# Filler matmuls around three-step norm tails, and a four-half interleaved projection at the start of the dense FFN and of the shared keys

A Trainium2 kernel in Tile, reviewed for correctness before it was run.

## The reference

~~~python
import jax, jax.numpy as jnp
from jax import lax
import numpy as np
D_MODEL = 1024
BATCH = 1
SEQ = 256
DEPTH = 2
CHUNK = 64
N_A = DEPTH // 2
N_B = DEPTH - N_A
RET_HEADS = 4
RET_QK_DIM = D_MODEL // RET_HEADS
RET_V_DIM = 2 * D_MODEL // RET_HEADS
ROPE_BASE = 10000.0
FOX_HEADS = 16
FOX_HEAD_DIM = D_MODEL // FOX_HEADS
Q_BLOCK = 128
FORGET_BIAS = 3.0
D_FF = 2816
N_EXPERTS = 8
TOP_K = 2
D_FF_EXPERT = 3584
N_DENSE = (DEPTH + 1) // 2
N_MOE = DEPTH // 2
EPS = 1e-6
kernel_name = "yoco_retention_fox_moe_trunk"
def rmsnorm(x, g):
    xf = x.astype(jnp.float32)
    y = xf * lax.rsqrt(jnp.mean(xf * xf, axis=-1, keepdims=True) + EPS)
    return (y * g.astype(jnp.float32)).astype(x.dtype)
def modulate(h, shift, scale):
    return h * (1.0 + scale[:, None, :]) + shift[:, None, :]
def rotary(x, pos):
    d = x.shape[-1]
    inv = 1.0 / (ROPE_BASE ** (jnp.arange(0, d, 2, dtype=jnp.float32) / d))
    ang = pos.astype(jnp.float32)[:, None] * inv[None, :]
    cos = jnp.cos(ang)[None, :, None, :]
    sin = jnp.sin(ang)[None, :, None, :]
    x1 = x[..., : d // 2].astype(jnp.float32)
    x2 = x[..., d // 2:].astype(jnp.float32)
    return jnp.concatenate([x1 * cos - x2 * sin, x2 * cos + x1 * sin], axis=-1).astype(x.dtype)
def retention(h, w_in, w_o):
    B, S, D = h.shape
    nc = S // CHUNK
    proj = h @ w_in
    q, k, v, g = jnp.split(proj, [D, 2 * D, 4 * D], axis=-1)
    pos = jnp.arange(S)
    q = rotary(q.reshape(B, S, RET_HEADS, RET_QK_DIM), pos)
    k = rotary(k.reshape(B, S, RET_HEADS, RET_QK_DIM), pos) * (RET_QK_DIM ** -0.5)
    v = v.reshape(B, S, RET_HEADS, RET_V_DIM)
    def to_chunks(t):
        return t.reshape(B, nc, CHUNK, RET_HEADS, -1).transpose(1, 0, 3, 2, 4).astype(jnp.float32)
    log_g = jnp.log(1.0 - 2.0 ** (-5.0 - jnp.arange(RET_HEADS, dtype=jnp.float32)))
    idx = jnp.arange(CHUNK, dtype=jnp.float32)
    intra_decay = jnp.exp(log_g[:, None, None] * jnp.abs(idx[:, None] - idx[None, :]))
    q_decay = jnp.exp(log_g[:, None] * (idx[None, :] + 1.0))[None, :, :, None]
    k_decay = jnp.exp(log_g[:, None] * (CHUNK - 1.0 - idx[None, :]))[None, :, :, None]
    chunk_decay = jnp.exp(log_g * CHUNK)[None, :, None, None]
    def step(state, qkv):
        qc, kc, vc = qkv
        scores = jnp.einsum('bhnd,bhmd->bhnm', qc, kc) * intra_decay
        o = (jnp.einsum('bhnm,bhmv->bhnv', scores, vc)
             + jnp.einsum('bhnd,bhdv->bhnv', qc, state) * q_decay)
        state = state * chunk_decay + jnp.einsum('bhmd,bhmv->bhdv', kc * k_decay, vc)
        return state, o
    state0 = jnp.zeros((B, RET_HEADS, RET_QK_DIM, RET_V_DIM), jnp.float32)
    _, o = lax.scan(step, state0, (to_chunks(q), to_chunks(k), to_chunks(v)))
    o = o.transpose(1, 0, 3, 2, 4).reshape(B, S, RET_HEADS, RET_V_DIM)
    mu = jnp.mean(o, axis=-1, keepdims=True)
    var = jnp.mean(jnp.square(o - mu), axis=-1, keepdims=True)
    y = ((o - mu) * lax.rsqrt(var + EPS)).reshape(B, S, 2 * D).astype(h.dtype)
    return (jax.nn.silu(g) * y) @ w_o
def fox_shared_kv(hn, w_kv, w_f, b_f):
    B, S, D = hn.shape
    k, v = jnp.split(hn @ w_kv, 2, axis=-1)
    k = k.reshape(B, S, FOX_HEADS, FOX_HEAD_DIM).transpose(0, 2, 1, 3)
    v = v.reshape(B, S, FOX_HEADS, FOX_HEAD_DIM).transpose(0, 2, 1, 3)
    log_f = jax.nn.log_sigmoid((hn @ w_f).astype(jnp.float32) + b_f.astype(jnp.float32))
    F = jnp.cumsum(log_f, axis=1).transpose(0, 2, 1)
    return k, v, F
def forgetting_attention(hn, w_qg, w_o, k, v, F):
    B, S, D = hn.shape
    nb = S // Q_BLOCK
    q, g = jnp.split(hn @ w_qg, 2, axis=-1)
    qb_all = q.reshape(B, nb, Q_BLOCK, FOX_HEADS, FOX_HEAD_DIM).transpose(1, 0, 3, 2, 4)
    Fq_all = F.reshape(B, FOX_HEADS, nb, Q_BLOCK).transpose(2, 0, 1, 3)
    key_pos = jnp.arange(S)
    scale = FOX_HEAD_DIM ** -0.5
    def block(args):
        qb, Fqb, i = args
        q_pos = i * Q_BLOCK + jnp.arange(Q_BLOCK)
        s = (jnp.einsum('bhqd,bhkd->bhqk', qb, k).astype(jnp.float32) * scale
             + (Fqb[..., :, None] - F[:, :, None, :]))
        s = jnp.where(key_pos[None, :] <= q_pos[:, None], s, -jnp.inf)
        p = jax.nn.softmax(s, axis=-1)
        return jnp.einsum('bhqk,bhkd->bhqd', p.astype(v.dtype), v)
    o = lax.map(block, (qb_all, Fq_all, jnp.arange(nb)))
    o = o.transpose(1, 0, 3, 2, 4).reshape(B, S, D)
    return (o * jax.nn.sigmoid(g)) @ w_o
def swiglu(h, w_gate, w_up, w_down):
    return (jax.nn.silu(h @ w_gate) * (h @ w_up)) @ w_down
def moe_swiglu(h, w_router, b_router, w_gate, w_up, w_down):
    logits = (h @ w_router).astype(jnp.float32) + b_router.astype(jnp.float32)
    top_val, top_idx = lax.top_k(logits, TOP_K)
    top_w = jax.nn.softmax(top_val, axis=-1)
    gates = jnp.sum(jax.nn.one_hot(top_idx, N_EXPERTS, dtype=jnp.float32) * top_w[..., None], axis=-2)
    gates = gates.astype(h.dtype)
    out = jnp.zeros_like(h)
    for e in range(N_EXPERTS):
        out = out + gates[..., e:e + 1] * swiglu(h, w_gate[e], w_up[e], w_down[e])
    return out
def setup_inputs(seed: int = 0) -> dict:
    key = jax.random.key(seed)
    ks = jax.random.split(key, 32)
    D = D_MODEL
    f32 = jnp.float32
    def nrm(k, shape):
        return jax.random.normal(k, shape, f32)
    def w(k, shape, fan_in, scale=1.0):
        return nrm(k, shape) * (scale * fan_in ** -0.5)
    return {
        "x": nrm(ks[0], (BATCH, SEQ, D)),
        "c": nrm(ks[1], (BATCH, D)),
        "ada_w": w(ks[2], (DEPTH, D, 6 * D), D, 0.5),
        "ada_b": 0.02 * nrm(ks[3], (DEPTH, 6 * D)),
        "norm_g": 1.0 + 0.01 * nrm(ks[4], (DEPTH, 2, D)),
        "ret_w_in": w(ks[5], (N_A, D, 6 * D), D),
        "ret_w_o": w(ks[6], (N_A, 2 * D, D), 2 * D),
        "kv_ada_w": w(ks[7], (D, 2 * D), D, 0.5),
        "kv_ada_b": 0.02 * nrm(ks[8], (2 * D,)),
        "kv_norm_g": 1.0 + 0.01 * nrm(ks[9], (D,)),
        "fox_w_kv": w(ks[10], (D, 2 * D), D),
        "fox_w_f": w(ks[11], (D, FOX_HEADS), D),
        "fox_b_f": FORGET_BIAS + 0.1 * nrm(ks[12], (FOX_HEADS,)),
        "fox_w_qg": w(ks[13], (N_B, D, 2 * D), D),
        "fox_w_o": w(ks[14], (N_B, D, D), D),
        "ffn_w_gate": w(ks[15], (N_DENSE, D, D_FF), D),
        "ffn_w_up": w(ks[16], (N_DENSE, D, D_FF), D),
        "ffn_w_down": w(ks[17], (N_DENSE, D_FF, D), D_FF),
        "router_w": w(ks[18], (N_MOE, D, N_EXPERTS), D),
        "router_b": 0.01 * nrm(ks[19], (N_MOE, N_EXPERTS)),
        "moe_w_gate": w(ks[20], (N_MOE, N_EXPERTS, D, D_FF_EXPERT), D),
        "moe_w_up": w(ks[21], (N_MOE, N_EXPERTS, D, D_FF_EXPERT), D),
        "moe_w_down": w(ks[22], (N_MOE, N_EXPERTS, D_FF_EXPERT, D), D_FF_EXPERT),
        "final_ada_w": w(ks[23], (D, 2 * D), D, 0.5),
        "final_ada_b": 0.02 * nrm(ks[24], (2 * D,)),
        "final_norm_g": 1.0 + 0.01 * nrm(ks[25], (D,)),
    }
def reference(x, c, ada_w, ada_b, norm_g, ret_w_in, ret_w_o, kv_ada_w, kv_ada_b, kv_norm_g,
              fox_w_kv, fox_w_f, fox_b_f, fox_w_qg, fox_w_o, ffn_w_gate, ffn_w_up, ffn_w_down,
              router_w, router_b, moe_w_gate, moe_w_up, moe_w_down, final_ada_w, final_ada_b,
              final_norm_g):
    c_act = jax.nn.silu(c)
    h = x
    shared = None
    for l in range(DEPTH):
        sh1, sc1, g1, sh2, sc2, g2 = jnp.split(c_act @ ada_w[l] + ada_b[l], 6, axis=-1)
        if l == N_A:
            kv_sh, kv_sc = jnp.split(c_act @ kv_ada_w + kv_ada_b, 2, axis=-1)
            hn_kv = modulate(rmsnorm(h, kv_norm_g), kv_sh, kv_sc)
            shared = fox_shared_kv(hn_kv, fox_w_kv, fox_w_f, fox_b_f)
        a = modulate(rmsnorm(h, norm_g[l, 0]), sh1, sc1)
        if l < N_A:
            mix = retention(a, ret_w_in[l], ret_w_o[l])
        else:
            j = l - N_A
            mix = forgetting_attention(a, fox_w_qg[j], fox_w_o[j], shared[0], shared[1], shared[2])
        h = h + g1[:, None, :] * mix
        m = modulate(rmsnorm(h, norm_g[l, 1]), sh2, sc2)
        if l % 2 == 0:
            i = l // 2
            ff = swiglu(m, ffn_w_gate[i], ffn_w_up[i], ffn_w_down[i])
        else:
            i = l // 2
            ff = moe_swiglu(m, router_w[i], router_b[i], moe_w_gate[i], moe_w_up[i], moe_w_down[i])
        h = h + g2[:, None, :] * ff
    f_sh, f_sc = jnp.split(c_act @ final_ada_w + final_ada_b, 2, axis=-1)
    return modulate(rmsnorm(h, final_norm_g), f_sh, f_sc)
_drawn_inputs = setup_inputs
def setup_inputs(seed=0):
    import zlib
    import numpy as np
    out = dict(_drawn_inputs(seed))
    spreads = {}
    factors = {'norm_g': 4.051,
     'kv_ada_b': 7.619,
     'kv_norm_g': 8.0,
     'fox_w_f': 3.667,
     'fox_b_f': 8.0,
     'router_b': 4.41,
     'final_norm_g': 34.59,
     'final_ada_b': 2.995}
    for name, (base, spread) in spreads.items():
        noise = np.random.default_rng([zlib.crc32(name.encode()), seed]).standard_normal(out[name].shape)
        drawn = base * np.exp(spread * noise) if base else spread * noise
        out[name] = __import__('jax').numpy.asarray(drawn.astype(out[name].dtype))
    for name, factor in factors.items():
        out[name] = (out[name] * factor).astype(out[name].dtype)
    return out
~~~

## The kernel before

This version passed the check below.

Parts that the change does not touch are left out, as marked.

~~~python
from contextlib import ExitStack
from functools import partial
import numpy as np
import concourse.bass as bass
import concourse.tile as tile
from concourse import mybir
from concourse._compat import with_exitstack
F32 = mybir.dt.float32
F32R = mybir.dt.float32r
I32 = mybir.dt.int32
AF = mybir.ActivationFunctionType
OP = mybir.AluOpType
AX = mybir.AxisListType
PSUM = bass.MemoryType.PSUM
D, S, KT, TT = 1024, 256, 8, 2
EPS = 1e-6
RH, CHUNK = 4, 64
FH = 16
DFF, NE, DFE = 2816, 8, 3584
NEG = -1e30
def constants():
    f = np.float32
# ... lines 23 to 41 left out
def trunk(ctx: ExitStack, tc: tile.TileContext, x, c, ada_w, ada_b, norm_g, ret_w_in, ret_w_o,
# ... lines 43 to 47 left out
    def pool(name, bufs=1, **kw):
        return tc.tile_pool(name=name, bufs=bufs, reuse_waits="tile", **kw)
# ... lines 50 to 52 left out
    BANKS = {"mm": 4, "at": 4}
    def bank(shape, name="pm", tag="mm"):
        return ps.tile(shape, F32, tag=tag, bufs=BANKS[tag], name=name)
# ... lines 56 to 60 left out
    class Ring:
# ... lines 62 to 68 left out
        def slots(self, phase):
            return (self.more if phase is not None and phase == self.phase else []) + self.base
        def tile(self, shape, phase=None):
            slots = self.slots(phase)
            i = self.n % sum(k for _, k in slots)
            self.n += 1
            for p, k in slots:
                if i < k:
                    return p.tile(shape, self.dtype, tag=self.tag, bufs=k, name=self.tag)
                i -= k
    NR, NW = 4, 6
    rawr, hir, lor = Ring("raw", F32, NR), Ring("whi", F32R, NW), Ring("wlo", F32R, NW)
    class Stream:
# ... lines 82 to 84 left out
        def load(self, upto):
            while self.loaded < min(upto, len(self.items)):
                it = self.items[self.loaded]
                raw = rawr.tile(it["shape"], it.get("phase"))
# ... lines 89 to 91 left out
        def step(self, later):
# ... lines 93 to 103 left out
            if it["by"] == "n":
                part, hs = raw[:, :, i * n // 2:(i + 1) * n // 2], [128, k, n // 2]
            else:
                part, hs = raw[:, i * k // 2:(i + 1) * k // 2, :], [128, k // 2, n]
            hi = hir.tile(hs, it["phase"])
            act.copy(hi, part)
            lo = lor.tile(hs, it["phase"])
            later.append(partial(vec.tensor_tensor, lo, part, hi.bitcast(F32), op=OP.subtract))
# ... lines 112 to 115 left out
        def done(self):
            del self.raws[self.used]
            self.used += 1
        def fill(self, spare, steps):
            later = []
            while self.used < len(self.items) and steps > 0:
                it = self.items[self.used]
                if "use" not in it and len(self.made) >= hir.size(it["phase"]) - spare:
                    break
                self.step(later)
                steps -= 1
            return later
        def half(self, steps=3):
            while not self.made:
                self.start()
            w = self.made.pop(0)
            later = self.fill(self.spare, steps)
            tick()
            for f in later:
                f()
            return w
        def start(self):
            later = []
            self.step(later)
            for f in later:
                f()
    stream = Stream()
    side, queue = [], []
    def tick():
        for g in side[::-1]:
            if next(g, "end") == "end":
# ... lines 147 to 151 left out
    def flush():
        while side or queue:
            tick()
    def split(hi, lo, src):
        act.copy(hi, src)
        vec.tensor_tensor(lo, src, hi.bitcast(F32), op=OP.subtract)
    p1 = ctx.enter_context(ExitStack())
# ... lines 159 to 162 left out
    ctx.enter_context(rpool("edge")).tile([128, 120], F32, name="edge")
    xin_pool = ctx.enter_context(ExitStack())
    xp = xin_pool.enter_context(rpool("xp"))
    crow = xp.tile([8, 128], F32, name="crow")
    nc.sync.dma_start(crow, c.rearrange("b (k p) -> (b k) p", p=128))
    cm = keep.tile([128, 904], F32, name="cm")
    nc.sync.dma_start(cm[:, :256], misc[:, :256])
    ident, ones, tri, stri, iota = (cm[:, i * 128:(i + 1) * 128] for i in range(5))
    fmask, prio = cm[:, 640:896], cm[:, 896:904]
    xt = xp.tile([128, TT, D], F32, name="xt")
    nc.sync.dma_start(xt, x.rearrange("b (t p) d -> p (b t) d", p=128))
    invd = keep.tile([128, 1], F32, name="invd")
    vec.memset(invd, 1.0 / D)
    epsc = keep.tile([128, 1], F32, name="epsc")
    keep.tile([128, 24], F32, name="keeppad")
    vec.memset(epsc, EPS)
    csil = keep.tile([128, KT], F32, name="csil")
    vcol = keep.tile([128, 152], F32, name="vcol")
    ng = lambda i: vcol[:, 112 + i * 8:120 + i * 8]
    kvg = vcol[:, 144:152]
    hT = np1.tile([128, KT, S], F32, name="hT")
    wf = np1.tile([128, KT, FH], F32, name="wf")
    bf = np1.tile([128, FH], F32, name="bf")
    rw = np1.tile([128, KT, 32], F32, name="rw")
    rb_ = np1.tile([128, 1], F32, name="rb_")
    fold = np1.tile([128, NE], F32, name="fold")
    cols, rowp, early_rows = {}, [], []
    def ada_add(acc, raw, kt, kt0=0):
        if kt == kt0:
            vec.tensor_scalar(acc, raw[:, kt % 2, :], csil[:, kt:kt + 1], None, op0=OP.mult)
        else:
            vec.scalar_tensor_tensor(acc, raw[:, kt % 2, :], csil[:, kt:kt + 1], acc, op0=OP.mult, op1=OP.add)
    def ada_acc():
        return np1.tile([128, D], F32, tag="adaacc", bufs=4, name="adaacc")
    def ada_col(acc, key, bias):
# ... lines 198 to 202 left out
        t = keep.tile([128, 8], F32, name=f"ada_{key}")
# ... lines 204 to 209 left out
    def ada_row(acc, key, off, plus, times):
        t = keep.tile([128, D], F32, name=key)
        off_t = rowp[0].tile([128, D], F32, tag="rowb", name="rowb")
# ... lines 213 to 220 left out
        if times is not None:
            g = rowp[0].tile([128, D], F32, tag="rowb", name="rowg")
# ... lines 223 to 250 left out
    ADA = ("sh1", "sc1", "g1", "sh2", "sc2", "g2")
# ... lines 252 to 254 left out
    kept = []
    def gap():
        if kept:
            g = kept.pop(0)
# ... lines 259 to 262 left out
            kept.clear()
    def ada_items(src, offset, pitch, finish, keep_back=False, rows=False):
        hold = {}
        def use(raw, kt):
# ... lines 267 to 280 left out
        return [dict(src=rearr(src, offset + s * 256 * pitch, pitch, 2, D), shape=[128, 2, D],
                     use=lambda raw, k, s=s: use(raw, 2 * s + k)) for s in range(4)]
    def ada_cols(l, name, keep_back=False):
        src, off, pitch, bias = ada_src(l, name)
        return ada_items(src, off, pitch, lambda acc: ada_col(acc, f"{name}_{l}", bias), keep_back)
    def kv_cols(i, key, keep_back=False):
        return ada_items(kv_ada_w, i * D, 2 * D,
                         lambda acc: ada_col(acc, key, vcol[:, 96 + i * 8:104 + i * 8]), keep_back)
    def rows(src, off, pitch, key, bias, plus, times):
        return ada_items(src, off, pitch, lambda acc: ada_row(acc, key, bias, plus, times), rows=True)
    def gain(key, g, name):
        t = keep.tile([128, KT], F32, name=name)
# ... lines 293 to 308 left out
    NJ, EJ = DFF // 256, DFE // 512
# ... lines 310 to 328 left out
    for j in range(4):
        wx += want(fox_w_o, j * 256 * D, D, K2)
    stream.items += first_items("sc1") + first_items("sh1")
    stream.items.insert(7, wr.pop(0))
    stream.items += mixed(
        wr + wf_ + wx,
        ada_cols(0, "g1") + ada_cols(0, "sh2") + ada_cols(0, "sc2") + ada_cols(0, "g2", True)
# ... lines 336 to 341 left out
    chunks = [(e, j, min(2, EJ - j)) for e in range(NE) for j in range(0, EJ, 2)]
    for before, chunk in zip([None] + chunks, chunks + [None]):
        if chunk:
            e, j, n = chunk
            for src in (moe_w_gate, moe_w_up):
                off = e * D * DFE + j * 512
                if n == 1:
                    stream.items += want4(src, off, DFE, "moe")
                else:
                    for k in range(0, KT, 2):
                        stream.items += want(src, off + k * 128 * DFE, DFE, K2, "moe")
        if before:
            e, j, n = before
            for i in range(2 * n):
                stream.items += want(moe_w_down, (e * DFE + j * 512 + i * 256) * D, D, K2, "moe")
    def rsqrt(p, v, shape, name):
        iv = p.tile(shape, I32, name=name + "i", tag="rs_i", bufs=2)
        y = p.tile(shape, F32, name=name + "y", tag="rs_y", bufs=2)
        t = p.tile(shape, F32, name=name + "t", tag="rs_t", bufs=2)
# ... lines 361 to 374 left out
    class Norm:
        def __init__(self, p):
            self.p, self.sq, self.n = p, [], 0
            self.st = bank([128, TT], name="st", tag="at")
            self.v = p.tile([128, TT], F32, name="nv")
        def square(self, kt):
            if kt == 0:
                act.activation(self.v[:, 0:1], epsc, AF.Sqrt)
            sq = self.p.tile([128, S], F32, tag="mt", bufs=8, name="sq")
            act.activation(sq, hT[:, kt, :], AF.Square)
            self.sq.append(sq)
        def sum(self, upto=KT):
            while self.n < min(upto, len(self.sq)):
                for t in range(TT):
                    mm(self.st[:, t:t + 1], self.sq[self.n][:, t * 128:(t + 1) * 128], invd,
                       start=(self.n == 0 and t == 0), stop=(self.n == KT - 1), skip_group_check=True)
                self.n += 1
        def finish(self, fillers=(gap, gap)):
            self.sum()
            fillers[0]()
            p = self.p
            v = self.v
            act.activation(v, self.st, AF.Sqrt, bias=epsc)
            r = p.tile([128, TT], F32, name="nr")
            u = p.tile([128, TT], F32, name="nu")
            vec.tensor_scalar(u, self.st, EPS, -0.5, op0=OP.add, op1=OP.mult)
            newton(r, u, v)
            dg = p.tile([128, TT, 128], F32, name="dg")
            for t in range(TT):
                vec.tensor_scalar(dg[:, t, :], ident, r[:, t:t + 1], None, op0=OP.mult)
            self.rb = bank([128, S], name="rb", tag="at")
            mm(self.rb, ones, dg.rearrange("p t k -> p (t k)"), start=True, stop=True)
            fillers[1]()
        def modulate(self, g, sh, hi, lo=None):
            ts = []
            for kt in range(KT):
                t = self.p.tile([128, S], F32, tag="mt", bufs=8, name="mt")
                ts.append(t)
                vec.scalar_tensor_tensor(t, hT[:, kt, :], g[:, kt:kt + 1], self.rb, op0=OP.mult, op1=OP.mult)
            yield
            for kt, t in enumerate(ts):
                act.activation(hi[:, kt, :], t, AF.Identity, bias=sh[:, kt:kt + 1])
            if lo is not None:
                for kt, t in enumerate(ts):
                    vec.scalar_tensor_tensor(lo[:, kt, :], t, sh[:, kt:kt + 1], hi[:, kt, :].bitcast(F32),
                                             op0=OP.add, op1=OP.subtract)
                    yield
    def run(gen):
        for _ in gen:
            pass
    PASSES = ((0, 0), (1, 0), (0, 1))
    def proj_b(dst, xs, first=False):
        if first:
            w = [stream.half(), stream.half()]
            for i, (a, b) in enumerate(PASSES):
                for kt in range(KT):
                    for j in range(2):
                        mm(dst[:, j, :], w[j][a][:, kt, :], xs[b][:, kt, :], start=(kt + i + j == 0),
                           stop=(i == 2 and kt == KT - 1), skip_group_check=True)
            return
        for j in range(2):
            w = stream.half()
            for i, (a, b) in enumerate(PASSES):
                for kt in range(KT):
                    mm(dst[:, j, :], w[a][:, kt, :], xs[b][:, kt, :],
                       start=(kt == 0 and i == 0), stop=(kt == KT - 1 and i == 2))
    def proj_a(dsts, w, xs, kt0, nk, first, last):
        for t, dst in enumerate(dsts):
            for k in range(nk):
                for i, (a, b) in enumerate(PASSES):
                    mm(dst, xs[b][:, kt0 + k, t * 128:t * 128 + 128], w[a][:, k, :],
                       start=(first and k == 0 and i == 0), stop=(last and k == nk - 1 and i == 2))
    def proj_a4(dsts, xs):
        for i in range(4):
            proj_a(dsts, stream.half(), xs, i * 2, 2, i == 0, i == 3)
    def out_acc(acc, xs, nk, first, last, gcol=None, norm=None):
        for nt in range(KT):
            if nt % 4 == 0:
                w = stream.half(0 if last else 3)
            for k in range(nk):
                for i, (a, b) in enumerate(PASSES):
                    mm(acc[nt // 2][:, nt % 2, :], w[a][:, k, nt % 4 * 128:nt % 4 * 128 + 128], xs[b][:, k, :],
                       start=(first and nt % 2 == 0 and k == 0 and i == 0),
                       stop=(last and k == nk - 1 and i == 2), skip_group_check=True)
            if last:
                if nt % 2:
                    for m in (nt - 1, nt):
                        vec.scalar_tensor_tensor(hT[:, m, :], acc[m // 2][:, m % 2, :], gcol[:, m:m + 1],
                                                 hT[:, m, :], op0=OP.mult, op1=OP.add)
                        norm.square(m)
                norm.sum(nt - 2)
    def accs():
        return [bank([128, 2, S], name=f"acc{i}") for i in range(4)]
    vrow = xp.tile([128, 2, 128], F32, name="vrow")
# ... lines 469 to 471 left out
    act.dma_start(vrow[96:112, 0, :], kv_ada_b.rearrange("(k p) -> k p", p=128))
    stream.load(NR)
    pv = bank([128, KT], tag="at")
    nc.tensor.transpose(pv, crow, ident[0:8, 0:8])
    act.activation(csil, pv, AF.Silu)
    norm = Norm(np1)
    for kt in range(0, KT, 2):
        px = bank([128, 2, S], name="px")
        for j in range(2):
            for t in range(TT):
                nc.tensor.transpose(px[:, j, t * 128:(t + 1) * 128],
                                    xt[:, t, (kt + j) * 128:(kt + j + 1) * 128], ident)
        act.copy(hT[:, kt:kt + 2, :], px)
        norm.square(kt)
        norm.square(kt + 1)
        norm.sum(kt)
    for _ in range(4):
        stream.start()
    norm.finish()
    pv = bank([128, 152], tag="at")
    nc.tensor.transpose(pv[:, 112:152], vrow[0:40, 1, :], ident[0:40, 0:40])
# ... lines 493 to 504 left out
    with ExitStack() as st:
        rp = st.enter_context(rpool("rp"))
        ah = rp.tile([128, KT, S], F32R, name="ah")
        al = rp.tile([128, KT, S], F32R, name="al")
        sh = keep.tile([128, KT], F32, name="ada_sh1_0")
# ... lines 510 to 523 left out
        rot = rp.tile([128, 2, S], F32, name="rot")
# ... lines 525 to 527 left out
        def rotary(name, first=False):
            pq = bank([128, 2, S], name="pq")
            proj_b(pq, xs, first)
            t1 = rp.tile([128, 2, S], F32, tag="rt1", name="rt1")
            t2 = rp.tile([128, 2, S], F32, tag="rt2", name="rt2")
            q = rp.tile([128, 2, S], F32, tag=name, bufs=2, name=name)
# ... lines 534 to 538 left out
        def token_major(name, fn):
            dst = [bank([128, 512], name="pa") for _ in range(TT)]
            proj_a4(dst, xs)
            o = rp.tile([128, TT, 512], F32, tag=name, bufs=2, name=name)
# ... lines 543 to 545 left out
        def mix(h, q, k, v, sg, dec):
# ... lines 547 to 551 left out
            sd = rp.tile([128, 384], F32, tag="sd", bufs=1, name="sd")
            vec.tensor_tensor(sd, pst, dec, op=OP.mult)
            yield
            yield
            po = [bank([128, 512], name="po", tag="at") for _ in range(TT)]
            mm(po[0], sd[:, 0:128], v[:, 0, :], start=True, stop=True)
            mm(po[1], sd[:, 128:256], v[:, 0, :], start=True, stop=False)
            mm(po[1], sd[:, 256:384], v[:, 1, :], start=False, stop=True)
            mv = rp.tile([128, TT, 2], F32, tag="mv", bufs=2, name="mv")
            for t in range(TT):
                bs = rp.tile([128, 6], F32, tag="bs", bufs=2, name="bs")
                vec.bn_stats(bs, po[t])
                vec.bn_aggr(mv[:, t, :], bs)
            var = rp.tile([128, TT], F32, tag="var", bufs=2, name="var")
# ... lines 566 to 574 left out
            if h == 0:
                rp.tile([128, 32], F32, name="rppad")
            zh = rp.tile([128, 4, S], F32R, tag="zh", bufs=3, name="zh")
            zl = rp.tile([128, 4, S], F32R, tag="zl", bufs=3, name="zl")
            if h == 0:
                rp.tile([128, 16], F32, name="rppad2")
            zs[h] = (zh, zl)
            for kk in range(0, 4, 2):
                pz = bank([128, 2, S], name="pz", tag="at")
                for j in range(2):
                    for t in range(TT):
                        nc.tensor.transpose(pz[:, j, t * 128:(t + 1) * 128],
                                            sg[:, t, (kk + j) * 128:(kk + j + 1) * 128], ident)
                split(zh[:, kk:kk + 2, :], zl[:, kk:kk + 2, :], pz)
                yield
        for h in range(RH):
            if h == 1:
                act.dma_start(cm[:, 256:], misc[:, 256:])
                for i in (rw, rb_):
                    vec.memset(i, 0.0)
                vec.tensor_tensor(fold, ident[:, 0:NE], ident[:, 32:32 + NE], op=OP.add)
                for i in (64, 96):
                    vec.tensor_tensor(fold, fold, ident[:, i:i + NE], op=OP.add)
                act.dma_start(wf, fox_w_f.rearrange("(k p) h -> p k h", p=128))
                act.dma_start(bf, row_bcast(fox_b_f, 0, FH))
                act.dma_start(rw[:, :, 0:NE], router_w.rearrange("l (k p) e -> p (l k) e", p=128))
                act.dma_start(rb_[0:NE, :], router_b.rearrange("l e -> e l"))
            dec = rp.tile([128, 384], F32, tag="dec", bufs=2, name="dec")
            act.dma_start(dec, decay[:, h, :])
            q, k = rotary("qT", h == 0), rotary("kT")
            v, sg = token_major("v", AF.Copy), token_major("sg", AF.Silu)
            queue.append(mix(h, q, k, v, sg, dec))
        acc = accs()
        for h in range(RH):
            for kk in range(0, 4, 2):
                last = h == RH - 1 and kk == 2
                if last:
                    flush()
                    norm = Norm(np1)
                zh, zl = zs[h]
                out_acc(acc, (zh[:, kk:kk + 2, :], zl[:, kk:kk + 2, :]), 2, h == 0 and kk == 0, last,
                        cols.get("g1_0"), norm)
        norm.finish()
    with ExitStack() as st:
        fp = st.enter_context(rpool("fp"))
        mh = fp.tile([128, KT, S], F32R, name="mh")
        ml = fp.tile([128, KT, S], F32R, name="ml")
        run(norm.modulate(gain("sc2_0", ng(1), "G01"), cols["sh2_0"], mh, ml))
        xs = (mh, ml)
        acc = accs()
        hid = []
        for j in range(NJ + 1):
            if j < NJ:
                pg = bank([128, 2, S], name="pg", tag="at")
                proj_b(pg, xs, j == 0)
                hd = fp.tile([128, 2, S], F32, tag="hd", bufs=2, name="hd")
                act.activation(hd, pg, AF.Silu)
                pu = bank([128, 2, S], name="pu", tag="at")
                proj_b(pu, xs)
                vec.tensor_tensor(hd, pu, hd, op=OP.mult)
                hh = fp.tile([128, 2, S], F32R, tag="hh", bufs=2, name="hh")
                hl = fp.tile([128, 2, S], F32R, tag="hl", bufs=2, name="hl")
                if j == 0:
                    fp.tile([128, 16], F32, name="fppad")
                split(hh, hl, hd)
                hid.append((hh, hl))
            if j:
                last = j == NJ
                if last:
                    flush()
                    norm = Norm(np1)
                out_acc(acc, hid[j - 1], 2, j == 1, last, cols.get("g2_0"), norm)
        norm.finish()
    with ExitStack() as st:
        xp2 = st.enter_context(rpool("xp2"))
        S3 = [128, TT, FH]
        Ft = xp2.tile([128, TT, 80], F32, name="Ft")
        nsel = xp2.tile([80, FH], F32R, name="nsel")
        fz, fa, fe, fu, fl, fr = (xp2.tile(S3, F32, name=n) for n in ("fz", "fa", "fe", "fu", "fl", "fr"))
        mxs, sms = (xp2.tile([128, FH, 2], F32, name=n) for n in ("mx", "sm"))
        xp2.tile([128, 80], F32, name="xp2pad")
        kh = xp2.tile([128, KT, S], F32R, tag="kh", name="kh")
        kl = xp2.tile([128, KT, S], F32R, tag="kl", name="kl")
        qh = xp2.tile([128, KT, S], F32R, name="qh")
        ql = xp2.tile([128, KT, S], F32R, name="ql")
        xp2.tile([128, 16], F32, name="xp2pad2")
        rowp.append(xp2)
        side += early_rows
        Gk, Gq = gain("kvsc", kvg, "Gkv"), gain("sc1_1", ng(2), "G10")
        run(norm.modulate(Gk, cols["kvsh"], kh, kl))
        kv, xs = (kh, kl), (qh, ql)
        Fh = xp2.tile([80, 384], F32R, name="Fh")
        Fl = xp2.tile([80, 384], F32R, name="Fl")
        wfh = xp2.tile([128, KT, FH], F32R, name="wfh")
        wfl = xp2.tile([128, KT, FH], F32R, name="wfl")
        def forget():
            pfT = bank([FH, S], name="pfT", tag="at")
            for i, (a, b) in enumerate(PASSES):
                for kt in range(KT):
                    mm(pfT, (wfh, wfl)[a][:, kt, :], kv[b][:, kt, :], start=(i == 0 and kt == 0),
                       stop=(i == 2 and kt == KT - 1))
            fT = xp2.tile([128, S], F32, tag="fz2", bufs=2, name="fT")[0:FH, :]
            act.copy(fT, pfT)
            vec.memset(Ft, 0.0)
            yield
            yield
            pf = bank(S3, name="pf", tag="at")
            for t in range(TT):
                nc.tensor.transpose(pf[:, t, :], fT[:, t * 128:(t + 1) * 128], ident[0:FH, 0:FH])
            vec.tensor_tensor(fz, pf, bf[:, None, :].to_broadcast(S3), op=OP.add)
            vec.tensor_scalar(fa, fz, -1.0, None, op0=OP.mult)
# ... lines 686 to 700 left out
            for i in (0, 64):
                vec.tensor_scalar(nsel[i:i + FH, :], ident[i:i + FH, i:i + FH], -1.0, None, op0=OP.mult)
            yield
            yield
            pF = bank(S3, name="pF", tag="at")
            mm(pF[:, 0, :], tri, fz[:, 0, :], start=True, stop=True)
            mm(pF[:, 1, :], ones, fz[:, 0, :], start=True, stop=False)
            mm(pF[:, 1, :], tri, fz[:, 1, :], start=False, stop=True)
            for i in (0, 64):
                vec.tensor_copy(Ft[:, :, i:i + FH], pF)
            yield
            yield
            pFT = bank([80, 384], name="pFT", tag="at")
            for i, t in enumerate((0, 0, 1)):
                nc.tensor.transpose(pFT[:, i * 128:(i + 1) * 128], Ft[:, t, :], ident)
            split(Fh, Fl, pFT)
            yield
        def early():
            yield from norm.modulate(Gq, cols["sh1_1"], qh, ql)
        kT = xp2.tile([128, KT, S], F32, name="fkT")
        def keys(j):
            pk = bank([128, 2, S], name="pk")
            proj_b(pk, kv, j == 0)
            act.copy(kT[:, 2 * j:2 * j + 2, :], pk)
        def queries(j):
            pk = bank([128, 2, S], name="pk")
            proj_b(pk, xs)
            q = xp2.tile([128, 2, S], F32, tag="fqT", bufs=2, name="fqT")
            act.activation(q, pk, AF.Copy, scale=0.125)
            return q
        def inverse(sg):
            yield
            for n in range(4):
# ... lines 734 to 737 left out
        def out_gates(j):
            pk = bank([128, 2, S], name="pk")
            proj_b(pk, xs)
            sg = xp2.tile([128, 2, S], F32, tag="fsg", bufs=2, name="fsg")
            act.activation(sg, pk, AF.Exp, scale=-1.0)
            sgs[j] = sg
            side.append(inverse(sg.rearrange("p k n -> p (k n)")))
        def values(n):
            dst = [bank([128, 512], name="pv2") for _ in range(TT)]
            proj_a4(dst, kv)
            for t in range(TT):
                act.copy(vv[:, t, n * 512:(n + 1) * 512], dst[t])
        sgs = {}
        def pair(p, q):
            j, i = p // 2, p % 2
            heads = (2 * p, 2 * p + 1)
            yield
            pSs = [bank([128, 384], name="pS", tag="at") for _ in heads]
            for f in (Fh, Fl):
                for a, h in enumerate(heads):
                    sel = nsel[a * 64:a * 64 + FH, h:h + 1].to_broadcast([FH, 128])
                    mm(pSs[a], sel, f[a * 64:a * 64 + FH, :], start=(f is Fh), stop=False, skip_group_check=True)
            for t, sl in enumerate((slice(0, 128), slice(128, 384))):
                for a in range(2):
                    rows = slice(a * 64, a * 64 + 64)
                    mm(pSs[a][:, sl], q[rows, i, t * 128:t * 128 + 128], kT[rows, p, 0:t * 128 + 128],
                       start=False, stop=True, skip_group_check=True)
            dms = []
            for a, h in enumerate(heads):
                pS = pSs[a]
                dm = xp2.tile([128, 384], F32, tag="dm", bufs=3, name="dm")
# ... lines 769 to 780 left out
            yield
            for dm, h in zip(dms, heads):
                sm = sms[:, h, :]
                vec.reciprocal(sm, sm)
# ... lines 785 to 788 left out
            for dm in dms:
                pT = bank([128, 384], name="pT", tag="at")
                for b in range(3):
                    nc.tensor.transpose(pT[:, b * 128:(b + 1) * 128], dm[:, b * 128:(b + 1) * 128], ident)
                pts = xp2.tile([128, 384], F32, tag="pts", bufs=2, name="pts")
                act.copy(pts, pT)
                ptss.append(pts)
            yield
            oT = bank([128, S], name="oT", tag="at")
            for t in range(2):
                for a, h in enumerate(heads):
                    rows = slice(a * 64, a * 64 + 64)
                    mm(oT[rows, t * 128:256], vv[:, t, h * 64:h * 64 + 64], ptss[a][:, t * 256:t * 128 + 256],
                       start=(t == 0), stop=(t == 1), skip_group_check=True)
            z = xp2.tile([128, S], F32, tag="fz2", bufs=2, name="fz2")
            vec.tensor_tensor(z, oT, sgs[j][:, i, :], op=OP.mult)
            act.copy(fzh[:, p, :], z)
            yield
            vec.tensor_tensor(fzl[:, p, :], z, fzh[:, p, :].bitcast(F32), op=OP.subtract)
            yield
        def pause():
            yield
        side.append(early())
        keys(0)
        split(wfh, wfl, wf)
        keys(1)
        keys(2)
        side.append(forget())
        keys(3)
        vv = xp2.tile([128, TT, D], F32, name="vv")
        values(0)
        values(1)
        fzh = xp2.tile([128, KT, S], F32R, tag="kh", name="fzh")
        fzl = xp2.tile([128, KT, S], F32R, tag="kl", name="fzl")
        for j in range(4):
            q = queries(j)
            queue += [pair(2 * j, q), pause(), pair(2 * j + 1, q), pause()]
            out_gates(j)
        acc = accs()
        for j in range(4):
            if j == 3:
                flush()
                norm = Norm(np1)
            out_acc(acc, (fzh[:, 2 * j:2 * j + 2, :], fzl[:, 2 * j:2 * j + 2, :]), 2, j == 0, j == 3,
                    cols.get("g1_1"), norm)
    mo = ctx.enter_context(rpool("mo"))
    wp2 = ctx.enter_context(rpool("wp2"))
    rawr.extend(wp2, 4, "moe")
    mth = mo.tile([128, TT, D], F32R, name="mth")
    mtl = mo.tile([128, TT, D], F32R, name="mtl")
    htok = mo.tile([128, TT, D], F32, name="htok")
    P0 = mo.tile([128, TT, 2, 128], F32R, tag="P", name="P")
    gates = mo.tile([128, TT, NE], F32, name="gates")
    posm = mo.tile([128, TT, NE], F32, name="posm")
    flag = mo.tile([128, 1], I32, name="flag")
    mo.tile([128, 8], F32, name="mopad")
    stream.load(stream.used + rawr.size("moe"))
    with ExitStack() as st:
        rt = st.enter_context(rpool("rt"))
        strir, onesr = (rt.tile([128, 128], F32R, name=n) for n in ("strir", "onesr"))
        act.copy(strir, stri)
        act.copy(onesr, ones)
        phts = []
        def turn_h(t):
            for n in range(2):
                pm = bank([128, 4, 128], name="pht")
                for k in range(4):
                    nc.tensor.transpose(pm[:, k, :], hT[:, n * 4 + k, t * 128:(t + 1) * 128], ident)
                phts.append((htok[:, t, n * 512:(n + 1) * 512], pm.rearrange("p k n -> p (k n)")))
        norm.finish([partial(turn_h, 0), partial(turn_h, 1)])
        for dst, src in phts[:2]:
            act.copy(dst, src)
        m32 = rt.tile([128, KT, S], F32, name="m32")
        run(norm.modulate(gain("sc2_1", ng(3), "G11"), cols["sh2_1"], m32))
        for dst, src in phts[2:]:
            act.copy(dst, src)
        pl = bank([128, S], name="pl", tag="at")
        for kt in range(KT):
            c = kt % 4 * 32
            mm(pl[c:c + 32, :], rw[:, kt, :], m32[:, kt, :], start=(kt < 4), stop=(kt >= 4), skip_group_check=True)
        for f in stream.fill(0, 1):
            f()
        lgT = rt.tile([128, S], F32, name="lgT")
        act.activation(lgT, pl, AF.Identity, bias=rb_)
        pms = []
        for t in range(TT):
            for n in range(2):
                pm = bank([128, 4, 128], name="pmt")
                for k in range(4):
                    nc.tensor.transpose(pm[:, k, :], m32[:, n * 4 + k, t * 128:(t + 1) * 128], ident)
                pm = pm.rearrange("p k n -> p (k n)")
                sl = slice(n * 512, (n + 1) * 512)
# ... lines 881 to 888 left out
        def top(src, name):
            m = mo.tile([128, TT], F32, name=name + "m")
            vec.tensor_reduce(m, src, axis=AX.X, op=OP.max)
            eq = rt.tile(sh3, F32, name=name + "e")
            vec.tensor_tensor(eq, src, b8(m), op=OP.is_equal)
            vec.tensor_tensor(eq, eq, prb, op=OP.mult)
            pm_ = rt.tile([128, TT], F32, name=name + "p")
            vec.tensor_reduce(pm_, eq, axis=AX.X, op=OP.max)
            oh = mo.tile(sh3, F32, name=name + "o")
# ... lines 898 to 900 left out
        lg2 = rt.tile(sh3, F32, name="lg2")
        vec.scalar_tensor_tensor(lg2, oh1, -3e38, lg, op0=OP.mult, op1=OP.add)
        m2, oh2 = top(lg2, "t2")
        sel = rt.tile(sh3, F32R, name="sel")
# ... lines 905 to 922 left out
        cmax = rt.tile([128, 1], F32, name="cmax")
        rt.tile([128, 40], F32, name="rtpad")
# ... lines 925 to 927 left out
    def weigh():
        e2, g1 = (mo.tile([128, TT], F32, name=n) for n in ("e2", "g1"))
# ... lines 930 to 936 left out
        t8 = mo.tile(sh3, F32, name="t8")
# ... lines 938 to 943 left out
    with ExitStack() as st:
        ep = st.enter_context(pool("ep"))
        idr = ep.tile([128, 128], F32R, name="idr")
        act.copy(idr, ident)
        ex = {}
        def gather(e, P=None):
            pair = (e, e + 1)
            if P is None:
                P = mo.tile([128, TT, 2, 128], F32R, tag="P", name="P")
# ... lines 953 to 956 left out
            xes = [[ep.tile([128, KT, 128], F32R, tag=nm, bufs=3, name=nm) for nm in ("xeh", "xel")] for _ in pair]
# ... lines 958 to 972 left out
            for i in range(2):
# ... lines 974 to 976 left out
                PT = ex[e + i]["PT"] = ep.tile([128, S], F32R, tag="PT", bufs=3, name="PT")
                act.copy(PT, pPT)
                yield
        def turn(hds, res, after=0):
            for _ in range(after):
                yield
            for hd in hds:
# ... lines 984 to 987 left out
                hh = ep.tile([128, 4, 128], F32R, tag="ehh", bufs=2, name="ehh")
                hl = ep.tile([128, 4, 128], F32R, tag="ehl", bufs=2, name="ehl")
# ... lines 990 to 992 left out
        def down(e, j, n, res):
# ... lines 994 to 1001 left out
            yh = ep.tile([128, D], F32R, tag="yh", name="yh")
            yl = ep.tile([128, D], F32R, tag="yl", name="yl")
            ys = []
            for c in range(2):
                y = ep.tile([128, 512], F32, tag="y", bufs=2, name="y")
# ... lines 1007 to 1011 left out
        def scatter(e, yh, yl):
            PT = ex[e]["PT"]
# ... lines 1014 to 1028 left out
        for e, j, n in chunks:
# ... lines 1030 to 1035 left out
            for _ in range(2):
# ... lines 1037 to 1044 left out
                if len(pgu) == 1:
                    for pd in pds:
                        hd = ep.tile([128, 512], F32, tag="ehd", bufs=2, name="ehd")
# ... lines 1048 to 1067 left out
    with ExitStack() as st:
        fn = st.enter_context(pool("fn"))
        ss, v, r, u = (fn.tile([128, TT], F32, name=n) for n in ("fss", "fv", "fr", "fu"))
        act.activation(v[:, 0:1], epsc, AF.Sqrt)
        os = []
        for t in range(TT):
            sq = fn.tile([128, D], F32, tag="fsq", bufs=2, name="fsq")
            act.activation(sq, htok[:, t, :], AF.Square, accum_out=ss[:, t:t + 1])
            o = fn.tile([128, D], F32, tag="fo", bufs=2, name="fo")
# ... lines 1077 to 1087 left out
def overflow(tc, pool, bank, rawr, ident, iota, posm, gates, mth, mtl, htok, g2row, pick,
# ... lines 1089 to 1091 left out
    with ExitStack() as st:
        op = st.enter_context(pool("ov"))
        with tc.For_i(0, NE, 1) as e:
            pk = op.tile([128, NE], F32, name="o_pk")
            nc.sync.dma_start(pk, pick[bass.ds(e, 1), :, :].rearrange("o p e -> p (o e)"))
            pe = op.tile([128, TT], F32, name="o_pe")
            ge = op.tile([128, TT], F32, name="o_ge")
            sc = op.tile([128, TT, NE], F32, name="o_sc")
# ... lines 1100 to 1103 left out
            P = op.tile([128, TT, 128], F32, name="o_P")
# ... lines 1105 to 1109 left out
            gs = op.tile([128, 1], F32, name="o_gs")
            vec.tensor_copy(gs, pg[:, 0:1])
            PT = op.tile([128, S], F32, name="o_PT")
# ... lines 1113 to 1116 left out
            xe = op.tile([128, KT, 128], F32, name="o_xe")
# ... lines 1118 to 1128 left out
            y = op.tile([128, D], F32, name="o_y")
            vec.memset(y, 0.0)
            for j in range(DFE // 512):
                pgu = []
                for w_ in (moe_w_gate, moe_w_up):
                    pd = bank([128, 512], name="o_pd")
                    for hf in range(2):
                        w = rawr.tile([128, 4, 512])
# ... lines 1137 to 1143 left out
                sg = op.tile([128, 512], F32, name="o_sg")
# ... lines 1145 to 1149 left out
                hT = op.tile([128, 4, 128], F32, name="o_hT")
                vec.tensor_copy(hT, pT)
                pd = [bank([128, 512], name="o_py") for _ in range(2)]
                for hf in range(2):
                    w = rawr.tile([128, 2, D])
# ... lines 1155 to 1170 left out
_INS = ["x", "c", "ada_w", "ada_b", "norm_g", "ret_w_in", "ret_w_o", "kv_ada_w", "kv_ada_b",
# ... lines 1172 to 1174 left out
def kernel(**inputs):
# ... lines 1176 to 1182 left out
    for name, a in data.items():
        a = np.ascontiguousarray(a)
        arrays[f"in_{name}_dram"] = a
        args.append(nc.dram_tensor(f"in_{name}_dram", a.shape, mybir.dt.from_np(a.dtype),
                                   kind="ExternalInput").ap())
    args.append(nc.dram_tensor("out_0_dram", (1, S, D), F32, kind="ExternalOutput").ap())
# ... lines 1189 to 1193 left out
~~~

## The change

The stretches around a norm leave the TensorEngine waiting on ACT and DVE, so `Norm.finish` can now issue short throwaway matmuls through `busy` to keep it active. The first projections of the dense FFN and of the shared keys, each after a norm, go through `proj_b2`. It fetches four weight halves up front and runs all hi·hi products of two PSUM banks before the first product that needs a low part, giving the low parts time to arrive. Side work that used to be ticked inside `half` is ticked between the passes instead. The arithmetic and the order in which weights are consumed stay the same.

~~~diff
--- before.py
+++ after.py
@@ -124,14 +124,15 @@
                     break
                 self.step(later)
                 steps -= 1
             return later
-        def half(self, steps=3):
+        def half(self, steps=3, beside=True):
             while not self.made:
                 self.start()
             w = self.made.pop(0)
             later = self.fill(self.spare, steps)
-            tick()
+            if beside:
+                tick()
             for f in later:
                 f()
             return w
         def start(self):
@@ -388,11 +389,15 @@
                 for t in range(TT):
                     mm(self.st[:, t:t + 1], self.sq[self.n][:, t * 128:(t + 1) * 128], invd,
                        start=(self.n == 0 and t == 0), stop=(self.n == KT - 1), skip_group_check=True)
                 self.n += 1
-        def finish(self, fillers=(gap, gap)):
+        def finish(self, fillers=(gap, gap), spans=()):
+            if spans:
+                busy(spans[0])
             self.sum()
             fillers[0]()
+            if spans:
+                busy(spans[1])
             p = self.p
             v = self.v
             act.activation(v, self.st, AF.Sqrt, bias=epsc)
             r = p.tile([128, TT], F32, name="nr")
@@ -404,8 +409,10 @@
                 vec.tensor_scalar(dg[:, t, :], ident, r[:, t:t + 1], None, op0=OP.mult)
             self.rb = bank([128, S], name="rb", tag="at")
             mm(self.rb, ones, dg.rearrange("p t k -> p (t k)"), start=True, stop=True)
             fillers[1]()
+            if spans:
+                busy(*spans[2:])
         def modulate(self, g, sh, hi, lo=None):
             ts = []
             for kt in range(KT):
                 t = self.p.tile([128, S], F32, tag="mt", bufs=8, name="mt")
@@ -421,9 +428,23 @@
                     yield
     def run(gen):
         for _ in gen:
             pass
+    def busy(*ns):
+        for n in ns:
+            mm(bank([128, 512], name="idle")[:, 0:n], ident, cm[:, 0:n], start=True, stop=True)
     PASSES = ((0, 0), (1, 0), (0, 1))
+    SPANS = (256, 512, 512)
+    def proj_b2(dsts, xs):
+        w = [stream.half(3 if j < 2 else 0, False) for j in range(4)]
+        for i, (a, b) in enumerate(PASSES):
+            for kt in range(KT):
+                for j in range(4):
+                    mm(dsts[j // 2][:, j % 2, :], w[j][a][:, kt, :], xs[b][:, kt, :], start=(kt + i + j % 2 == 0),
+                       stop=(i == 2 and kt == KT - 1), skip_group_check=True)
+            tick()
+            if i:
+                tick()
     def proj_b(dst, xs, first=False):
         if first:
             w = [stream.half(), stream.half()]
             for i, (a, b) in enumerate(PASSES):
@@ -613,9 +634,9 @@
                     norm = Norm(np1)
                 zh, zl = zs[h]
                 out_acc(acc, (zh[:, kk:kk + 2, :], zl[:, kk:kk + 2, :]), 2, h == 0 and kk == 0, last,
                         cols.get("g1_0"), norm)
-        norm.finish()
+        norm.finish(spans=SPANS)
     with ExitStack() as st:
         fp = st.enter_context(rpool("fp"))
         mh = fp.tile([128, KT, S], F32R, name="mh")
         ml = fp.tile([128, KT, S], F32R, name="ml")
@@ -625,13 +646,18 @@
         hid = []
         for j in range(NJ + 1):
             if j < NJ:
                 pg = bank([128, 2, S], name="pg", tag="at")
-                proj_b(pg, xs, j == 0)
+                if j:
+                    proj_b(pg, xs)
+                else:
+                    pu = bank([128, 2, S], name="pu", tag="at")
+                    proj_b2((pg, pu), xs)
                 hd = fp.tile([128, 2, S], F32, tag="hd", bufs=2, name="hd")
                 act.activation(hd, pg, AF.Silu)
-                pu = bank([128, 2, S], name="pu", tag="at")
-                proj_b(pu, xs)
+                if j:
+                    pu = bank([128, 2, S], name="pu", tag="at")
+                    proj_b(pu, xs)
                 vec.tensor_tensor(hd, pu, hd, op=OP.mult)
                 hh = fp.tile([128, 2, S], F32R, tag="hh", bufs=2, name="hh")
                 hl = fp.tile([128, 2, S], F32R, tag="hl", bufs=2, name="hl")
                 if j == 0:
@@ -643,9 +669,9 @@
                 if last:
                     flush()
                     norm = Norm(np1)
                 out_acc(acc, hid[j - 1], 2, j == 1, last, cols.get("g2_0"), norm)
-        norm.finish()
+        norm.finish(spans=SPANS)
     with ExitStack() as st:
         xp2 = st.enter_context(rpool("xp2"))
         S3 = [128, TT, FH]
         Ft = xp2.tile([128, TT, 80], F32, name="Ft")
@@ -717,12 +743,16 @@
             yield
         def early():
             yield from norm.modulate(Gq, cols["sh1_1"], qh, ql)
         kT = xp2.tile([128, KT, S], F32, name="fkT")
-        def keys(j):
-            pk = bank([128, 2, S], name="pk")
-            proj_b(pk, kv, j == 0)
-            act.copy(kT[:, 2 * j:2 * j + 2, :], pk)
+        def keys(js):
+            pks = [bank([128, 2, S], name="pk") for _ in js]
+            if len(js) == 2:
+                proj_b2(pks, kv)
+            else:
+                proj_b(pks[0], kv)
+            for j, pk in zip(js, pks):
+                act.copy(kT[:, 2 * j:2 * j + 2, :], pk)
         def queries(j):
             pk = bank([128, 2, S], name="pk")
             proj_b(pk, xs)
             q = xp2.tile([128, 2, S], F32, tag="fqT", bufs=2, name="fqT")
@@ -808,14 +838,13 @@
             yield
         def pause():
             yield
         side.append(early())
-        keys(0)
+        keys((0, 1))
         split(wfh, wfl, wf)
-        keys(1)
-        keys(2)
+        keys((2,))
         side.append(forget())
-        keys(3)
+        keys((3,))
         vv = xp2.tile([128, TT, D], F32, name="vv")
         values(0)
         values(1)
         fzh = xp2.tile([128, KT, S], F32R, tag="kh", name="fzh")
~~~

## The check

The check is the build for the chip, then a run in the instruction-level simulator with its race detector on. The run must end, and the outputs must be finite and agree with the reference within bounds. The ways it can end:

A. it passes
B. a data race: two accesses to the same memory (SBUF, PSUM or DRAM) that nothing orders, a PSUM bank conflict among them
C. a semaphore race: a wait that different increments can meet, or an increment or clear that is not ordered with a wait and can change what the wait sees
D. deadlock or hang: instructions wait on each other for ever, whether the build finds the cycle, the simulator stops, or the run times out
E. NaN or inf turns up in an output or on the way
F. wrong values: finite, but they differ from the reference by more than the check allows
G. a read of memory that was never written or still holds another tile's data, or an access out of bounds
H. the build refuses the kernel: no space, an operand or instruction that the hardware rules do not allow, or a check of the builder such as low-precision accumulation
I. the chip stops the program with an error

## The review, before the run

**Weight ring (`whi`/`wlo`, `NW = 6`).** This place deserves the least trust. `proj_b2` holds four popped halves before any matmul reads them.
- Both call sites follow a last `out_acc`, which pops two halves with `half(0 ...)`. The stream therefore arrives part empty.
- `fill` stops at `hir.size(...) - spare`. The value of `spare` is not shown.
- With `spare = 2`, after the second `half` there are 2 popped + 4 made = 6. The third and fourth calls use `steps = 0`, giving 4 + 2 = 6, which fits.
- With `spare = 1`, a seventh half would be written in code before the first is read. Its copy would wait for the slot of `w[0]`.
- The matmuls that free that slot need only `w[0..3]`, which are the oldest tiles and were written earlier. Nothing closes a cycle. The old `first` path, with two held halves, overshot the same way under that value.
- `while not self.made: self.start()` covers an empty list.

**Order of weights.** Pops stay first in, first out. In the FFN, `dsts[j // 2]` gives halves 0 and 1 to `pg`, and 2 and 3 to `pu`, as two `proj_b` calls did. Keys 0 and 1 map likewise, and `zip(js, pks)` copies each bank to its own `kT` columns.

**PSUM accumulation flags.** Each destination `[128, 2, S]` is exactly one 2 KiB bank.
- `start=(kt + i + j % 2 == 0)` fires once per bank, at `j` = 0 and 2.
- The PSUM page of the Trainium skill says such a start clears the written bits of the whole bank. The first product of the odd half then overwrites, and later ones add.
- Per output the order is still pass, then `kt`, so the sums are unchanged.
- Ticked matmuls between passes write other banks.

**PSUM slots, tag `mm` (4).** Each `finish(spans=SPANS)` writes three `idle` tiles.
- The previous four `acc` banks are last read by the `scalar_tensor_tensor` calls in `out_acc`, which precede `finish`. Those reads do not depend on the fillers.
- `idle` tiles have no reader and are released after their write. The FFN's `acc` is first written later and starts with `start=True`.
- `keys((0, 1))` holds two of four banks.

**PSUM slots, tag `at` (4).** FFN trip 0 now holds `pg` and `pu` together through the ticks, leaving two banks. `flush()` ran before the norm, so no retention `mix` work is live. `st` and `rb` are finished with once `run(norm.modulate(...))` is done. A ticked bank that had to wait would not stop the remaining projection matmuls from being ready.

**Filler operands.** `cm[:, 0:n]` with n ≤ 512 covers `ident`, `ones`, `tri` and `stri`. Columns 256 onward are loaded at `h == 1`, before the first `finish` with spans. All operands are F32, and N = 512 fits one bank. The first and last `finish` calls pass no spans. `busy` is defined before it is first called.

**Ticks and side work.**
- `proj_b2` gives 1 + 2 + 2 = 5 ticks against 4 before.
- `early()` needs about ten resumptions to end. It gets 5 + 2 + 2 from the keys and 8 from the values before `queries(0)` reads `qh`/`ql`.
- `forget()` is still appended after key 2, with the same ticks after it.
- `split(wfh, wfl, wf)` still precedes `forget`.

**Ada columns.** At most 6 stream steps occur in `proj_b2`, against up to 12 before. Later FFN trips fill three steps per half over 60 more halves, so the backlog should be gone before `cols["kvsh"]`, `gain("kvsc", ...)` and `gain("sc1_1", ...)` are looked up.

**FFN branches.** For `j == 0`, `pu` is allocated and filled before `Silu`. For other `j` the old order holds. No undefined name and no new SBUF tile.

**Numerics.** Filler results are never read, so outputs should match the earlier version.

Chances: A 0.88, B 0.01, C 0.01, D 0.05, E 0.005, F 0.015, G 0.01, H 0.015, I 0.005.

Forecast: A

## The result

The version passed the check. It also gave the right result on a Trainium2 chip.

## An earlier try

An earlier version of this change deadlocked:

~~~text
DeadlockException: Deadlock detected!
Tile whi_4808 (needed by I-4809, InstTensorCopy from kernel.py::109) is waiting for a slot of tag 'whi' (without tag= or offset=, a tile's tag is its name) of pool 'wp' (bufs=6); all of that tag's slots are held by whi_4536, whi_4564, whi_4781, whi_4784, whi_4795, whi_4798.
Tile pc_4921 (needed by I-4926, InstMatmult from kernel.py::202) is waiting for a slot of tag 'at' of pool 'ps' (bufs=4); all of that tag's slots are held by pc_4689, pc_4690, pc_4920, rb_4712.
Tile raw_4986 (needed by I-4987, InstDMACopy from kernel.py::89) is waiting for a slot of tag 'raw' (without tag= or offset=, a tile's tag is its name) of pool 'wp' (bufs=4); all of that tag's slots are held by raw_4787, raw_4793, raw_4804, raw_4806.
If the tiles on a line above must be live at the same time, raise bufs= for their tag or give some of them another tag.
  line 1218, in kernel: with _tile.TileContext(nc) as tc:
~~~

From that version to this one:

~~~diff
--- before.py
+++ after.py
@@ -429,19 +429,19 @@
     def run(gen):
         for _ in gen:
             pass
     def busy(*ns):
         for n in ns:
             mm(bank([128, 512], name="idle")[:, 0:n], ident, cm[:, 0:n], start=True, stop=True)
     PASSES = ((0, 0), (1, 0), (0, 1))
     SPANS = (256, 512, 512)
     def proj_b2(dsts, xs):
-        w = [stream.half(beside=False) for _ in range(4)]
+        w = [stream.half(3 if j < 2 else 0, False) for j in range(4)]
         for i, (a, b) in enumerate(PASSES):
             for kt in range(KT):
                 for j in range(4):
                     mm(dsts[j // 2][:, j % 2, :], w[j][a][:, kt, :], xs[b][:, kt, :], start=(kt + i + j % 2 == 0),
                        stop=(i == 2 and kt == KT - 1), skip_group_check=True)
             tick()
             if i:
                 tick()
     def proj_b(dst, xs, first=False):
~~~

## Why

**Weight ring.** This place decides the case, because an earlier try differs only in this line.
- The try had `w = [stream.half(beside=False) for _ in range(4)]`, with the default of three steps in all four calls. `fill` tests `len(self.made)`, which no longer counts halves that `self.made.pop(0)` has handed out. The third and fourth calls could therefore refill behind halves that no matmul had yet read.
- The tool reported `whi_4808` waiting while `whi_4536, whi_4564, whi_4781, whi_4784, whi_4795, whi_4798` held all six slots. Line 109 counts out to `act.copy(hi, part)`.
- In code order the six holders are written first, then `whi_4808`, and only then the matmuls of `proj_b2`. Pops are first in, first out, so the held `w` are the oldest of these tiles. Pass 2 reads their high parts again through `(0, 1)`, so none is released before that pass.
- The present line, `stream.half(3 if j < 2 else 0, False)`, lets only the first two calls refill. With a `spare` of two, two popped plus four made is six. The last two calls only pop while `made` is not empty, so under that value no seventh half is written before the passes.

**How the try's cycle may have closed.** `rb_4712` stands among the holders of the `at` banks. At the keys site, `side.append(early())` precedes `keys((0, 1))`, and `early()` reads `self.rb` inside the ticks. Those reads come after the four halves in code, so `rb` stays live there. In the FFN the reads are over before the halves, so the keys site fits better.

`pc_4921` is later than `rb_4712` in number, and its matmul waits for those banks. A closed chain in code order would be:
- `whi_4808` waits for the remaining passes;
- on TensorE those passes stand behind the matmul into `pc_4921`;
- that matmul waits for reads that free one of those banks, such as the reads of `rb` on VectorE (the lines that read `pc` are left out);
- those reads stand behind the subtract that follows `whi_4808`.

This is inferred. Line 202 falls among lines left out of `ada_col`, and the message does not print the edges.

**Accumulation.** `start=(kt + i + j % 2 == 0)` fires once per bank, for `j` 0 and 2 at the first product. The odd half then finds its written bits clear and overwrites, as the Trainium skill's PSUM page describes. Dropping `% 2` would leave the second bank without a start, and its sums would depend on old bits (not run).

**Filler banks.** `idle` uses tag `mm`, whose four `acc` banks are last read inside `out_acc`, before `finish`. No line reads `idle`. `cm[:, 0:n]` is fully loaded at `h == 1`, before the first call with `spans`. Passing `spans` to the first `finish` would come before that load (not run).

**FFN trip 0.** `pg` and `pu` take two of the four `at` banks. `dsts[j // 2]` keeps halves 0 and 1 for `pg`, and 2 and 3 for `pu`.

**Not settled.** The value of `spare`, whether the ticks were necessary to the try's cycle, and whether the fillers save any time.

## On a chip

The version gave the right result on a Trainium2 chip, so its values on silicon are covered by that run. Whether the `busy` matmuls keep the clock gate of the Trainium skill's TensorE page open is not shown by any run above.

## The review in hindsight

The forecast was right, and the deciding step was the count in the ring, made for `spare = 2`: "The third and fourth calls use `steps = 0`, giving 4 + 2 = 6, which fits." It named the place that the earlier try had broken.

The fallback beside it is a real flaw. For a seventh half the review said the matmuls that free the slot "need only `w[0..3]`" and concluded "Nothing closes a cycle." In the earlier try a seventh half did wait on a full ring, and the build found a deadlock. That bullet looked only at the weights those matmuls read, and not at what stands between the passes: the `tick()` calls, whose side work can take `at` banks and, through `early()`, still reads `rb`.

The same gap shows in "A ticked bank that had to wait would not stop the remaining projection matmuls from being ready." The try lists an `at` bank, `pc_4921`, as a waiter in the deadlock; that it was taken in a tick is inferred, since the lines that start that work are left out. The review considered `rb` only for the FFN, where it is finished with. At the keys site `norm.modulate(Gq, ...)` reads it again, and `side += early_rows` can add further work to the ticks.

If `spare` is two, the pass rests on the bound of six and not on a seventh being harmless.

## What to carry to other kernels

When a change holds more tiles of a ring before the first read, count held plus prefetched tiles against `bufs`, and check whether the prefetch limit counts tiles already handed out. Do not wave through one tile too many because its slot frees on matmuls whose operands exist: look at what other work stands between them and which banks that work needs. Stopping the refill for the later fetches was the whole difference between the try that deadlocked and the version that passed.
